# A change to a kernel

A Trainium2 kernel in Tile. Each change is traced through the code before it is run; then its result is given, and at the end why.

## The inputs

From the reference program:

~~~python
D_MODEL = 1024
BATCH = 1
SEQ = 512
DEPTH = 2
N_A = DEPTH // 2
N_B = DEPTH - N_A
MEM_LEN = 256
MEM_HEADS = 4
MEM_DH = D_MODEL // (2 * MEM_HEADS)
MEM_WIDTH = MEM_HEADS * MEM_DH
GLA_HEADS = 4
GLA_DV = D_MODEL // (2 * GLA_HEADS)
GLA_DK = GLA_DV // 2
GLA_QK = GLA_HEADS * GLA_DK
GLA_V = GLA_HEADS * GLA_DV
GLA_RANK = 16
GLA_TAU = 16.0
GLA_CHUNK = 64
NSA_HEADS = 8
NSA_GROUPS = 2
NSA_HPG = NSA_HEADS // NSA_GROUPS
NSA_DH = D_MODEL // (2 * NSA_HEADS)
NSA_WIDTH = NSA_HEADS * NSA_DH
KV_WIDTH = NSA_GROUPS * NSA_DH
CMP_BLOCK = 32
CMP_STRIDE = 16
CMP_HIDDEN = 256
SEL_BLOCK = 64
SEL_TOPN = 16
WINDOW = 512
Q_BLOCK = 128
FFN_DIM = ((8 * D_MODEL // 3 + 127) // 128) * 128
CONV_WIDTH = 3
EPS = 1e-6
A_PROJ = 2 * GLA_QK + 2 * GLA_V + GLA_RANK + MEM_WIDTH
B_PROJ = NSA_WIDTH + 3 * NSA_HEADS + MEM_WIDTH
SHARED_KV_PROJ = 6 * KV_WIDTH
F32 = jnp.float32
DEPTH_2 = 1
D_MIX = D_MODEL
SC_WIDTH = D_MIX // 4
SC_GROUPS = 4
SC_KERNEL = 3
GDN_WIDTH = D_MIX // 2
def setup_inputs(seed=0):
    out = dict(first_inputs(seed))
    for name, value in second_inputs(seed + 1).items():
        if name != "x":
            out[name + "_2"] = value
    return out
def setup_inputs(seed=0):
    import zlib
    import numpy as np
    out = dict(_drawn_inputs(seed))
    spreads = {}
    factors = {'g_mem': 8.0,
     'conv_b': 6.011,
     'a_b_alpha': 8.0,
     'a_g_head': 4.194,
     'g_kv': 8.0,
     'pe_k': 8.0,
     'w_norm_mix_2': 2.681,
     'w_gdn_norm_2': 28.567,
     'w_norm_ffn_2': 12.223,
     'w_norm_final_2': 7.743,
     'g_ffn': 3.217,
     'pe_v': 8.0}
    for name, (base, spread) in spreads.items():
        noise = np.random.default_rng([zlib.crc32(name.encode()), seed]).standard_normal(out[name].shape)
        drawn = base * np.exp(spread * noise) if base else spread * noise
        out[name] = __import__('jax').numpy.asarray(drawn.astype(out[name].dtype))
    for name, factor in factors.items():
        out[name] = (out[name] * factor).astype(out[name].dtype)
    return out
~~~

## The kernel

This version passes the check below. Parts that the changes do not touch are left out, as marked.

~~~python
import math
from contextlib import contextmanager
import numpy as np
import concourse.bacc as bacc
import concourse.bass as bass
import concourse.tile as tile
from concourse import mybir
from concourse.bass_utils import run_bass_kernel_spmd
F32 = mybir.dt.float32
F32R = mybir.dt.float32r
AF = mybir.ActivationFunctionType
ALU = mybir.AluOpType
AX = mybir.AxisListType
PSUM = bass.MemoryType.PSUM
P = 128
T = 512
D = 1024
KC = 8
FF = 2816
NJ = FF // P
EPS = 1e-6
CHUNKS = ((0, 6), (6, 12), (12, 17), (17, 22))
NEG = -1.0e30
def unit_list():
    u = []
    full = tuple(range(KC))
    def f(key, src, l, cols):
        u.append((key, src, l, full, cols, P))
    def t(key, src, l, cols):
        u.append((key + (0,), src, l, (0, 1, 2, 3), cols, len(cols)))
        u.append((key + (1,), src, l, (4, 5, 6, 7), cols, len(cols)))
# ... lines 32 to 83 left out
def unit_map():
    m, off = {}, 0
    for key, src, l, kcs, cols, width in unit_list():
        m[key] = (off, len(kcs), width)
        off += P * len(kcs) * width
    return m, off
VEC = (("gmix", 16), ("gffn", 16), ("gmem", 16), ("gkv", 8), ("gfin", 8), ("wn2", 8), ("wf2", 8),
       ("wfin2", 8), ("cw", 132), ("cb", 44), ("fc2", 132), ("sconv", 6), ("gconv", 48),
       ("ghead", 1), ("gdnn", 1), ("pek", 16), ("pev", 16), ("alog", 16), ("dtb", 16))
CST = (("ident", 128), ("masks", 1024), ("tri", 128), ("strict", 128), ("nlow", 128),
       ("nones", 128), ("negm", 128))
CPH = (("mlev", 1152), ("alibi", 512), ("cdist", 128), ("qsc", 4))
SMALL = (("walpha", 256), ("wck2", 128), ("wcv2", 128))
def offsets(spec):
    m, o = {}, 0
    for n, w in spec:
        m[n] = (o, w)
        o += w
    return m, o
def constants():
# ... lines 104 to 106 left out
    masks = np.zeros((P, 8, P))
    mlev = np.zeros((P, 9, P))
    for l in range(7):
        h = 64 >> l
        blk, up = i // (2 * h), (i // h) % 2
        masks[:, l] = (blk[:, None] == blk[None, :]) & (up[:, None] == 0) & (up[None, :] == 1)
        mid = blk * 2 * h + h
        a = i[:, None]
        hi = (a >= mid[None, :]) & (a <= i[None, :]) & (up[None, :] == 1)
        lo = (a > i[None, :]) & (a < mid[None, :]) & (up[None, :] == 0)
        mlev[:, l] = (hi | lo) / 16.0
    masks[:, 7] = np.eye(P)
    mlev[:, 7] = (i[:, None] <= i[None, :]) / 16.0
    mlev[:, 8] = (i[:, None] > i[None, :]) / 16.0
    c["masks"], c["mlev"] = masks.reshape(P, -1), mlev.reshape(P, -1)
    c["tri"] = i[:, None] <= i[None, :]
    c["strict"] = i[:, None] < i[None, :]
# ... lines 124 to 134 left out
    c["qsc"] = 0.125 * 2.0 ** (np.arange(4)[None, :] + 4 * (i[:, None] >= 64) + 1.0)
    cat = lambda spec: np.concatenate([np.asarray(c[n], np.float32).reshape(P, w) for n, w in spec], axis=1)
    return cat(CST), cat(CPH)
def layout(inp):
# ... lines 139 to 142 left out
    wp = np.zeros(total, np.float32)
    for key, src, l, kcs, cols, width in unit_list():
        w = x[src] if l is None else x[src][l]
        off = m[key][0]
        v = wp[off:off + P * len(kcs) * width].reshape(P, len(kcs), width)
        v[:, :, :len(cols)] = w.reshape(-1, P, w.shape[-1])[list(kcs)][:, :, cols].transpose(1, 0, 2)
    col = lambda a: np.asarray(a, np.float32).reshape(-1, P).T
    rep = lambda a: np.broadcast_to(np.tile(np.asarray(a, np.float32).reshape(-1), 4)[None, :], (P, 16))
    pe = lambda a: a.reshape(16, P).T
    vec = {"gmix": col(x["g_mix"]), "gffn": col(x["g_ffn"]), "gmem": col(x["g_mem"]), "gkv": col(x["g_kv"]),
# ... lines 153 to 156 left out
           "pev": pe(x["pe_v"]), "alog": rep(x["gdn_a_log_2"]), "dtb": rep(x["gdn_dt_bias_2"])}
    vec = np.concatenate([vec[n].reshape(P, w) for n, w in VEC], axis=1)
    wal = np.zeros((P, 256), np.float32)
    wal[:16] = x["a_w_alpha"][0]
    wal[16] = x["a_b_alpha"][0]
    w2 = lambda a: a.reshape(2, P, 64).transpose(1, 0, 2).reshape(P, P)
    small = np.concatenate([wal, w2(x["w_ck2"]), w2(x["w_cv2"])], axis=1)
    ck = lambda a: a.reshape(4, 4, P, 256).transpose(0, 2, 1, 3).reshape(4, P, 1024)
    wc1 = np.stack([ck(x["w_ck1"]), ck(x["w_cv1"])])
# ... lines 166 to 169 left out
    return {k: np.ascontiguousarray(v, dtype=np.float32) for k, v in out.items()}
class Net:
    def __init__(self, tc, ins, out):
        self.tc, self.nc, self.ins, self.out = tc, tc.nc, ins, out
        nc = self.nc
        self.V, self.A, self.G, self.PE = nc.vector, nc.scalar, nc.gpsimd, nc.tensor
        self.umap = unit_map()[0]
        self.voff, self.nv = offsets(VEC)
        self.coff, self.ncst = offsets(CST)
        self.n = 0
        self.flip = 0
        pool = lambda name, bufs, **k: tc.tile_pool(name=name, bufs=bufs, **k)
        self.pools = (pool("keep", 1), pool("wpool", 3), pool("xr", 16), pool("tiny", 6))
        self.stag, self.ptag = "s", "aux"
    def __enter__(self):
        self.keep, self.wpool, self.xr, self.tiny = [p.__enter__() for p in self.pools]
        return self
    def __exit__(self, *a):
        for p in reversed(self.pools):
            p.__exit__(*a)
    @contextmanager
    def phase(self, name, sbuf, psum):
        self.sbufs, self.pbufs = sbuf, psum
        with self.tc.tile_pool(name=name + "_s", bufs=1, reuse_waits="tile") as self.scr, \
                self.tc.tile_pool(name=name + "_p", bufs=1, space=PSUM, reuse_waits="tile") as self.ps:
            yield
    @contextmanager
    def stream(self, stag, ptag):
        old = self.stag, self.ptag
        self.stag, self.ptag = stag, ptag
        yield
        self.stag, self.ptag = old
    def on(self, stag, ptag, gen):
        it = iter(gen)
        while True:
            with self.stream(stag, ptag):
                try:
                    next(it)
                except StopIteration as e:
                    return e.value
            yield
    def name(self, s):
        self.n += 1
        return f"{s}{self.n}"
    def s(self, shape=(P, T), tag=None, bufs=None):
        tag = tag or self.stag
        return self.scr.tile(list(shape), F32, tag=tag, name=self.name(tag), bufs=bufs or self.sbufs[tag])
    def r(self, shape=(P, T), tag=None, bufs=None):
        return self.s(shape, tag, bufs).bitcast(F32R)
    def xsplit(self, src, gain):
        h = self.xr.tile([P, T], F32R, tag="xr", name=self.name("xh"))
        l = self.xr.tile([P, T], F32R, tag="xr", name=self.name("xl"))
        return self.split(src, gain, pair=(h, l))
    def t(self, shape, tag="t", bufs=None):
        tag = self.stag + tag
        return self.tiny.tile(list(shape), F32, tag=tag, name=self.name(tag), bufs=bufs)
    def p(self, shape=(P, T), tag=None):
        tag = tag or self.ptag
        return self.ps.tile(list(shape), F32, tag=tag, name=self.name(tag), bufs=self.pbufs[tag])
    def mm(self):
        return self.p(tag="mm")
    def v(self, name, i=0, n=1):
        o = self.voff[name][0] + i
        return self.vec[:, o:o + n]
    def c(self, name):
        o, w = self.coff[name]
        return self.cst[:, o:o + w]
    def phase_const(self, name):
        o, w = offsets(CPH)[0][name]
        t = self.s((P, w), "c_" + name, 1)
        self.nc.sync.dma_start(out=t, in_=self.ins["cph"][:, o:o + w])
        return t
    def setup(self):
        nc, sync = self.nc, self.nc.sync
        self.x = [self.keep.tile([P, T], F32, name=f"x{k}") for k in range(KC)]
        self.vec = self.keep.tile([P, self.nv], F32, name="vec")
        self.small = self.keep.tile([P, 512], F32, name="small")
        self.cst = self.keep.tile([P, self.ncst], F32, name="cst")
        sync.dma_start(out=self.vec, in_=self.ins["vec"])
        for k in range(KC):
            (sync if k % 2 else nc.scalar).dma_start(out=self.x[k], in_=self.ins["xT"][k])
        self.A.dma_start(out=self.cst, in_=self.ins["cst"])
        self.A.dma_start(out=self.small, in_=self.ins["small"])
        self.ident = self.c("ident")
        self.masks = self.c("masks").rearrange("p (l t) -> p l t", l=8)
        self.ones = self.keep.tile([P, 1], F32, name="ones")
        self.G.memset(self.ones, 1.0)
    def weights(self, *key):
        off, nk, width = self.umap[key]
        n = nk * width
        raw = self.wpool.tile([P, 1024], F32, tag="raw", name=self.name("raw"), bufs=4)
        hi = self.wpool.tile([P, 1024], F32R, tag="whi", name=self.name("whi"), bufs=3)
        lo = self.wpool.tile([P, 1024], F32R, tag="wlo", name=self.name("wlo"), bufs=3)
        self.nc.sync.dma_start(out=raw[:, :n], in_=self.ins["wp"][off:off + P * n].rearrange("(p n) -> p n", p=P))
        self.A.activation(out=hi[:, :n], in_=raw[:, :n], func=AF.Copy)
        self.V.tensor_tensor(out=lo[:, :n], in0=raw[:, :n], in1=hi[:, :n].bitcast(F32), op=ALU.subtract)
        view = lambda t: t[:, :n].rearrange("p (k w) -> p k w", k=nk)
        return view(hi), view(lo)
    def acc3(self, out, wh, wl, xh, xl, first, last):
        mm = self.PE.matmul
        mm(out=out, lhsT=wh, rhs=xh, start=first, stop=False)
        mm(out=out, lhsT=wh, rhs=xl, start=False, stop=False)
        mm(out=out, lhsT=wl, rhs=xh, start=False, stop=last)
    def proj(self, key, xs, n=T):
        wh, wl = self.weights(*key)
        ps = self.mm()
        nk = wh.shape[1]
        for k in range(nk):
            self.acc3(ps[:, :n], wh[:, k], wl[:, k], xs[k][0], xs[k][1], k == 0, k == nk - 1)
        return ps
    def proj_tok(self, key, xs, nt):
        ps = [self.p((P, 2, 256), tag="mm") for _ in range(nt // 2)]
# ... lines 282 to 295 left out
    def split(self, src, gain=None, n=T, lo_eng=None, pair=None):
        h, l = pair or (self.r()[:, :n], self.r()[:, :n])
        if gain is None:
            self.A.activation(out=h, in_=src, func=AF.Copy)
            (lo_eng or self.V).tensor_tensor(out=l, in0=src, in1=h.bitcast(F32), op=ALU.subtract)
        else:
            self.A.activation(out=h, in_=src, func=AF.Copy, scale=gain)
            self.V.scalar_tensor_tensor(out=l, in0=src, scalar=gain, in1=h.bitcast(F32), op0=ALU.mult,
                                        op1=ALU.subtract)
        return h, l
    def table(self):
        self.tc.keep_in_program_order(self.nc.scalar.preload_act_table_set("natural_log_exp_and_others"))
    def sigmoid(self, out, src):
        self.A.activation(out=out, in_=src, func=AF.Abs)
        self.A.activation(out=out, in_=out, func=AF.Exp, scale=-1.0)
        self.A.activation(out=out, in_=out, func=AF.Ln, bias=1.0)
        self.V.scalar_tensor_tensor(out=out, in0=src, scalar=0.0, in1=out, op0=ALU.min, op1=ALU.subtract)
        self.A.activation(out=out, in_=out, func=AF.Exp)
    def silu(self, x, eng=None):
        g = self.s(x.shape)
        self.sigmoid(g, x)
        (eng or self.V).tensor_tensor(out=x, in0=x, in1=g, op=ALU.mult)
    def rsqrt(self, src, shape, scale, eps):
        v, y, w = self.t(shape, "rs_v"), self.t(shape, "rs_y"), self.t(shape, "rs_w")
        self.V.tensor_scalar(out=v, in0=src, scalar1=scale, scalar2=eps, op0=ALU.mult, op1=ALU.add)
        self.A.activation(out=w, in_=v, func=AF.Ln)
        self.A.activation(out=y, in_=w, func=AF.Exp, scale=-0.5)
        self.V.tensor_tensor(out=w, in0=y, in1=y, op=ALU.mult)
        self.V.tensor_tensor(out=w, in0=w, in1=v, op=ALU.mult)
        self.V.tensor_scalar(out=w, in0=w, scalar1=-0.5, scalar2=1.5, op0=ALU.mult, op1=ALU.add)
        o = self.t(shape, "rs_o", bufs=8)
        self.V.tensor_tensor(out=o, in0=y, in1=w, op=ALU.mult)
        return o
    def bcast(self, cols, ps=None):
        ps = self.p() if ps is None else ps
        for t, c in enumerate(cols):
            self.PE.transpose(ps[:, t * P:(t + 1) * P], c.to_broadcast([P, P]), self.ident)
        return ps
    def square_sum(self, tiles, scales=None, n=T, adds=None):
        acc = None
# ... lines 336 to 347 left out
    def col_sum(self, acc, n=T):
        ps = self.p()
        for t in range(n // P):
            self.PE.matmul(out=ps[:, t:t + 1], lhsT=acc[:, t * P:(t + 1) * P], rhs=self.ones, start=True, stop=True)
        return ps[:, :n // P]
    def rstd(self, acc, n=T):
        return self.rsqrt(self.col_sum(acc, n), [P, n // P], 1.0 / D, EPS)
    def spread(self, rs, n=T):
        ps = self.bcast([rs[:, t:t + 1] for t in range(n // P)])
        R = self.s()[:, :n]
        self.V.tensor_copy(R, ps[:, :n])
        return R
    def row_rstd(self, sqs, scale, eps):
        n = len(sqs)
        ps = self.p()
        for i, q in enumerate(sqs):
            for t in range(4):
                self.PE.matmul(out=ps[:, t * n + i:t * n + i + 1], lhsT=q[:, t * P:(t + 1) * P], rhs=self.ones,
                               start=True, stop=True)
        return self.rsqrt(ps[:, :4 * n], [P, 4 * n], scale, eps)
    def stack(self, src, g, n=T):
        a, b = slice(64 * g, 64 * g + 64), slice(64 - 64 * g, 128 - 64 * g)
        o = self.r()[:, :n]
        self.A.activation(out=o[a], in_=src[a], func=AF.Copy)
        self.V.tensor_tensor(out=o[b], in0=src[a], in1=o[a].bitcast(F32), op=ALU.subtract)
        return o
    def twice(self, src, g, h, l):
        a, b = slice(64 * g, 64 * g + 64), slice(64 - 64 * g, 128 - 64 * g)
        self.A.activation(out=h[a], in_=src[a], func=AF.Copy)
        self.V.tensor_tensor(out=l[a], in0=src[a], in1=h[a].bitcast(F32), op=ALU.subtract)
        self.A.activation(out=h[b], in_=src[a], func=AF.Copy)
        self.V.tensor_copy(l[b], l[a].bitcast(F32))
    def mem_kv(self, l):
        M = 256
        xs = []
        acc = None
# ... lines 384 to 402 left out
        if l == 0:
            self.G.tensor_tensor(out=acc[:, :M], in0=acc[:, :M], in1=acc[:, M:], op=ALU.add)
            self.mem_rs = self.keep.tile([P, 2], F32, name="mem_rs")
            self.V.tensor_copy(self.mem_rs, self.rstd(acc, M))
            self.mem_R = self.keep.tile([P, M], F32, name="mem_R")
# ... lines 408 to 423 left out
    def mem_head(self, h, q, mk, mv):
        M = 256
        kT = mk[h // 2][:, h % 2]
        pt = [self.s(), self.s()]
        for half in range(2):
            ps = self.p((P, 2, M))
            mx, sm = self.t([P, 2], "mx"), self.t([P, 2], "sm")
            for i in range(2):
                t = 2 * half + i
                self.PE.matmul(out=ps[:, i], lhsT=q[:, t * P:(t + 1) * P], rhs=kT, start=True, stop=True)
            self.V.tensor_reduce(out=mx, in_=ps, axis=AX.X, op=ALU.max, negate=True)
            e = self.s((P, 2, M))
            for i in range(2):
# ... lines 437 to 446 left out
            for m in range(2):
                self.V.tensor_copy(pt[m][:, half * M:(half + 1) * M], pp[:, m])
        po = self.p()
        for m in range(2):
            self.PE.matmul(out=po, lhsT=mv[m][:, h * P:(h + 1) * P], rhs=pt[m], start=m == 0, stop=m == 1)
        return self.split(po)
    def mem_attend(self, l, name, xs, R):
        mk, mv = yield from self.mem_kv(l)
        out = []
        for h in range(4):
            ps = self.proj((name, h), xs)
            q = self.s()
            self.V.scalar_tensor_tensor(out=q, in0=ps, scalar=P ** -0.5, in1=R, op0=ALU.mult, op1=ALU.mult)
            yield
            out.append(self.mem_head(h, q, mk, mv))
            yield
        return out
    def gla(self, xs, R, rs):
        V, A, G, PE = self.V, self.A, self.G, self.PE
        ident = self.ident
        ps = self.proj(("galr",), xs)
        alr = self.s()[:32]
        G.memset(alr, 1.0)
        V.tensor_tensor(out=alr[:16], in0=ps[:16], in1=R[:16], op=ALU.mult)
        q, k = [], []
        for i in range(2):
            ps = self.proj(("gq", i), xs)
            q.append(self.s())
            V.scalar_tensor_tensor(out=q[i], in0=ps, scalar=0.125, in1=R, op0=ALU.mult, op1=ALU.mult)
            ps = self.proj(("gk", i), xs)
            k.append(self.s())
            V.tensor_tensor(out=k[i], in0=ps, in1=R, op=ALU.mult)
        la = []
        wal = self.small[:17, 0:256]
        for half in range(2):
# ... lines 482 to 490 left out
            h, lo = self.r((P, 2, 256)), self.r((P, 2, 256))
            A.activation(out=h, in_=e, func=AF.Copy)
            V.tensor_tensor(out=lo, in0=e, in1=h.bitcast(F32), op=ALU.subtract)
            la += [(h[:, i], lo[:, i]) for i in range(2)]
        ml = self.s((P, 9, P), "E").rearrange("p l t -> p (l t)")
        o, w = offsets(CPH)[0]["mlev"]
        self.nc.sync.dma_start(out=ml, in_=self.ins["cph"][:, o:o + w])
        mlev = self.scr.tile([P, 1152], F32R, tag="mlev", name="mlev", bufs=1)
        V.tensor_copy(mlev, ml)
        v = [self.s() for _ in range(4)]
        for i in range(2):
            pss = self.proj_tok(("gv", i), xs, 4)
            for t in range(4):
                A.activation(out=v[t][:, i * 256:(i + 1) * 256], in_=pss[t // 2][:, t % 2], func=AF.Copy,
                             scale=rs[:, t:t + 1])
        yield
        outs, rss = [], []
        for p in range(2):
            S = None
            po = [self.p(tag="acc") for _ in range(2)]
            for t in range(4):
                tok = slice(t * P, (t + 1) * P)
                E = self.s((P, 9, P), "E")
                el = self.t([P, 1], "el")
                for g in range(3):
                    ps = self.p((P, 3, P))
                    rhs = mlev[:, g * 384:(g + 1) * 384]
                    sl = slice(p * P, (p + 1) * P)
                    PE.matmul(out=ps, lhsT=la[t][0][:, sl], rhs=rhs, start=True, stop=False)
                    PE.matmul(out=ps, lhsT=la[t][1][:, sl], rhs=rhs, start=False, stop=True)
                    A.activation(out=E[:, 3 * g:3 * g + 3], in_=ps, func=AF.Exp)
                V.tensor_copy(el, E[:, 7, P - 1:])
                for l in range(7):
                    h = 64 >> l
                    f = lambda ap: ap.rearrange("p (b u h) -> p b u h", u=2, h=h)
                    e = f(E[:, l])
                    V.tensor_tensor(out=e[:, :, 1], in0=e[:, :, 1], in1=f(q[p][:, tok])[:, :, 1], op=ALU.mult)
                    G.tensor_tensor(out=e[:, :, 0], in0=e[:, :, 0], in1=f(k[p][:, tok])[:, :, 0], op=ALU.mult)
                V.tensor_tensor(out=E[:, 7], in0=E[:, 7], in1=q[p][:, tok], op=ALU.mult)
                V.tensor_tensor(out=E[:, 8], in0=E[:, 8], in1=k[p][:, tok], op=ALU.mult)
                for hh in range(2):
                    rows = slice(64 * hh, 64 * hh + 64)
                    hd = 2 * p + hh
                    am = self.s((P, 8, P), "am")
                    for g in range(2):
                        ps = self.p((P, 4, P))
                        for l in range(4):
                            lv = 4 * g + l
                            a, b = (E[rows, lv],) * 2 if lv < 7 else (k[p][rows, tok], q[p][rows, tok])
                            PE.matmul(out=ps[:, l], lhsT=a, rhs=b, start=True, stop=True)
                        V.tensor_tensor(out=am[:, 4 * g:4 * g + 4], in0=ps, in1=self.masks[:, 4 * g:4 * g + 4],
                                        op=ALU.mult)
                    G.tensor_tensor(out=am[:, 0:4], in0=am[:, 0:4], in1=am[:, 4:8], op=ALU.add)
                    G.tensor_tensor(out=am[:, 0:2], in0=am[:, 0:2], in1=am[:, 2:4], op=ALU.add)
                    G.tensor_tensor(out=am[:, 0], in0=am[:, 0], in1=am[:, 1], op=ALU.add)
                    o = po[hh][:, tok]
                    PE.matmul(out=o, lhsT=v[t][:, hd * P:(hd + 1) * P], rhs=am[:, 0], start=True, stop=S is None)
                    if S is not None:
                        PE.matmul(out=o, lhsT=S[rows], rhs=E[rows, 7], start=False, stop=True)
                if t == 3:
                    break
                pk = self.p((P, P))
                PE.transpose(pk, E[:, 8], ident)
                kt = self.s((P, P), "kt", 2)
                A.activation(out=kt, in_=pk, func=AF.Copy)
                pS = self.p((P, P))
                for hh in range(2):
                    rows = slice(64 * hh, 64 * hh + 64)
                    hd = 2 * p + hh
                    PE.matmul(out=pS[rows], lhsT=kt[:, rows], rhs=v[t][:, hd * P:(hd + 1) * P], start=True, stop=True)
                Sn = self.s((P, P), "S", 3)
                if S is None:
                    V.tensor_copy(Sn, pS)
                else:
                    V.scalar_tensor_tensor(out=Sn, in0=S, scalar=el, in1=pS, op0=ALU.mult, op1=ALU.add)
                S = Sn
                yield
            sqs = []
            for hh in range(2):
                o, sq = self.s(), self.s()
                A.activation(out=sq, in_=po[hh], func=AF.Square)
                V.tensor_copy(o, po[hh])
                outs.append(o)
                sqs.append(sq)
            rss.append(self.row_rstd(sqs, 1.0 / P, EPS))
            yield
        return outs, rss
    def gated_norm(self, outs, cols, gain, gates):
        cat = []
        for h in range(4):
            pb = self.bcast(cols[h])
            o = outs[h]
            self.V.scalar_tensor_tensor(out=o, in0=o, scalar=gain, in1=pb, op0=ALU.mult, op1=ALU.mult)
            self.V.tensor_tensor(out=o, in0=o, in1=gates[h], op=ALU.mult)
            cat.append(self.split(o, lo_eng=self.G))
        return cat
    def silu_gates(self, name, xs, R):
        out = []
        for i in range(4):
            ps = self.proj((name, i), xs)
            z = self.s()
            self.V.tensor_tensor(out=z, in0=ps, in1=R, op=ALU.mult)
            self.silu(z, self.G)
            out.append(z)
            yield
        return out
    def fill_a(self, xs, R):
        m = yield from self.mem_attend(0, "amq", xs, R)
        yield from self.add_proj("ao", 0, m)
        return (yield from self.silu_gates("gr", xs, R))
    def fill_b(self, xs, R):
        m = yield from self.mem_attend(1, "bmq", xs, R)
        yield from self.add_proj("bo", 0, m)
    def merge(self, *gens, rates=None):
        out, live = [None] * len(gens), list(range(len(gens)))
        while live:
            for i in list(live):
                for _ in range(rates[i] if rates else 1):
                    try:
                        next(gens[i])
                    except StopIteration as e:
                        out[i] = e.value
                        live.remove(i)
                        break
        return out
    def add_proj(self, name, part, cat, done=None):
        for u in range(4):
            wh, wl = self.weights(name, part, u)
            for i in range(2):
                o = 2 * u + i
                ps = self.mm()
                c = slice(i * P, (i + 1) * P)
                for k in range(4):
                    self.acc3(ps, wh[:, k, c], wl[:, k, c], cat[k][0], cat[k][1], k == 0, k == 3)
                self.V.tensor_tensor(out=self.x[o], in0=self.x[o], in1=ps, op=ALU.add)
                if done is not None:
                    done(o)
            yield
    def conv(self, src, taps, width, bias=None, out=None):
        V = self.V
        o = self.s() if out is None else out
        if bias is None:
            V.tensor_scalar(out=o, in0=src[:, 0:T], scalar1=taps(0), scalar2=None, op0=ALU.mult)
        else:
            V.tensor_scalar(out=o, in0=src[:, 0:T], scalar1=taps(0), scalar2=bias, op0=ALU.mult, op1=ALU.add)
        for j in range(1, width):
            V.scalar_tensor_tensor(out=o, in0=src[:, j:j + T], scalar=taps(j), in1=o, op0=ALU.mult, op1=ALU.add)
        return o
    def padded(self, ps, R, width):
        w = width - 1
        t = self.s((P, 520), "pad")
        self.G.memset(t[:, 0:w], 0.0)
        self.V.tensor_tensor(out=t[:, w:w + T], in0=ps, in1=R, op=ALU.mult)
        return t[:, :w + T]
    def ffn(self, b, xs, R, done):
        V, A, G = self.V, self.A, self.G
        def pair(j):
            pa = self.proj(("up", b, j, 0), xs)
            pad = self.padded(pa, R, 3)
            if b < 2:
                c = self.conv(pad, lambda i: self.v("cw", (3 * b + i) * NJ + j), 3, self.v("cb", b * NJ + j))
            else:
                c = self.conv(pad, lambda i: self.v("fc2", 2 * NJ * i + j), 3)
            A.activation(out=c, in_=c, func=AF.Silu)
            pb = self.proj(("up", b, j, 1), xs)
            if b < 2:
                G.tensor_tensor(out=c, in0=c, in1=R, op=ALU.mult)
                V.tensor_tensor(out=c, in0=pb, in1=c, op=ALU.mult)
            else:
                pad = self.padded(pb, R, 3)
                w = self.conv(pad, lambda i: self.v("fc2", 2 * NJ * i + NJ + j), 3)
                G.tensor_tensor(out=c, in0=c, in1=w, op=ALU.mult)
            return self.split(c, lo_eng=self.G)
        def down(ci, gs):
            for o in range(KC):
                ps = self.proj(("dn", b, ci, o), gs)
                V.tensor_tensor(out=self.x[o], in0=self.x[o], in1=ps, op=ALU.add)
                if ci == len(CHUNKS) - 1:
                    done(o)
        held = None
        for ci, (j0, j1) in enumerate(CHUNKS):
            gs = [pair(j0)]
            if held is not None:
                down(*held)
            gs += [pair(j) for j in range(j0 + 1, j1)]
            held = (ci, gs)
        down(*held)
    def feeder(self, gains, square=True, sq_scale=None):
        st = {"xs": [[] for _ in gains], "acc": None}
        def done(o):
            for i, g in enumerate(gains):
                st["xs"][i].append(self.xsplit(self.x[o], g(o)))
            if not square:
                return
            sq = self.s()
            if sq_scale is None:
                self.A.activation(out=sq, in_=self.x[o], func=AF.Square)
            else:
                self.A.activation(out=sq, in_=self.x[o], func=AF.Square, scale=sq_scale(o))
            if st["acc"] is None:
                st["acc"] = sq
            else:
                self.G.tensor_tensor(out=st["acc"], in0=st["acc"], in1=sq, op=ALU.add)
        return st, done
    def compress(self, kv):
        V, A, PE = self.V, self.A, self.PE
        flat = []
        for src, pe in zip(kv, ("pek", "pev")):
            F = [self.s((P, 8, 64)) for _ in range(2)]
# ... lines 700 to 710 left out
        for u in range(4):
            w = []
            for i in range(2):
                w.append(self.wpool.tile([P, 4, 256], F32, tag="raw", name=self.name("raw"), bufs=4))
# ... lines 715 to 720 left out
        hT = []
# ... lines 722 to 739 left out
    def nsa(self, xs, R, rs):
        V, A, G, PE = self.V, self.A, self.G, self.PE
# ... lines 742 to 762 left out
        VSW = self.s((P, 4, 256), "VSW")
# ... lines 764 to 781 left out
        VC = self.s((64, 64), "VC", 1)
        V.tensor_copy(VC, pv)
        yield
        ps = self.proj(("gl",), xs)
        glr = self.s()
        V.tensor_tensor(out=glr[:24], in0=ps[:24], in1=R[:24], op=ALU.mult)
# ... lines 788 to 790 left out
        gates = self.s((P, 4, 8, 3), "gates", 1)
# ... lines 792 to 794 left out
        def scores(j, Q, qt):
# ... lines 796 to 834 left out
            return ec, es
        def values(qt, ec, es, po):
            tok = slice(qt * P, qt * P + P)
            pt = self.p((64, P), "tp")
# ... lines 839 to 860 left out
        for j in range(4):
# ... lines 862 to 864 left out
            Q = [self.stack(t, hh) for hh in range(2)]
# ... lines 866 to 893 left out
    def stick(self, xs, R, rs):
        V, A, G, PE = self.V, self.A, self.G, self.PE
        low = self.keep.tile([P, 2, P], F32R, name="low")
# ... lines 897 to 955 left out
    def gdn_gates(self, xs, R):
        V, A, PE = self.V, self.A, self.PE
        ps = self.proj(("gab",), xs)
        row = self.s()
        V.tensor_tensor(out=row[:8], in0=ps[:8], in1=R[:8], op=ALU.mult)
# ... lines 961 to 963 left out
        k = lambda n: self.keep.tile([P, 16], F32, name=n)
        f = lambda ap: ap.rearrange("p (c h) -> p c h", c=4)
        x, g, e, beta = k("g_x"), k("g_g"), k("g_e"), k("g_beta")
        V.tensor_tensor(out=f(x), in0=pt[:, :, 0:4], in1=f(self.v("dtb", 0, 16)), op=ALU.add)
        A.activation(out=e, in_=x, func=AF.Abs)
        A.activation(out=e, in_=e, func=AF.Exp, scale=-1.0)
        A.activation(out=e, in_=e, func=AF.Ln, bias=1.0)
        V.scalar_tensor_tensor(out=x, in0=x, scalar=0.0, in1=e, op0=ALU.max, op1=ALU.add)
        A.activation(out=g, in_=self.v("alog", 0, 16), func=AF.Exp)
        V.scalar_tensor_tensor(out=g, in0=x, scalar=-1.0, in1=g, op0=ALU.mult, op1=ALU.mult)
# ... lines 974 to 977 left out
        PE.matmul(out=pc[:, 0], lhsT=self.c("tri"), rhs=g, start=True, stop=True)
        PE.matmul(out=pc[:, 1], lhsT=self.c("nones"), rhs=g, start=True, stop=True)
        Gc, nG, eG, tot, tail = k("g_c"), k("g_n"), k("g_eg"), k("g_tot"), k("g_tail")
        V.tensor_copy(Gc, pc[:, 0])
        V.tensor_scalar(out=nG, in0=pc[:, 0], scalar1=-1.0, scalar2=None, op0=ALU.mult)
        V.scalar_tensor_tensor(out=tail, in0=pc[:, 1], scalar=-1.0, in1=nG, op0=ALU.mult, op1=ALU.add)
        A.activation(out=tail, in_=tail, func=AF.Exp)
        A.activation(out=tot, in_=pc[:, 1], func=AF.Exp, scale=-1.0)
        A.activation(out=eG, in_=Gc, func=AF.Exp)
        V.tensor_tensor(out=eG, in0=eG, in1=beta, op=ALU.mult)
        return Gc, nG, eG, tot, tail, beta
    def gdn_head(self, h, xs, R, gt):
        V, A, G, PE = self.V, self.A, self.G, self.PE
# ... lines 991 to 1003 left out
        sq = []
# ... lines 1005 to 1008 left out
        rs = self.row_rstd(sq, 1.0, EPS)
        yield
        pb = self.bcast([rs[:, 2 * t:2 * t + 1] for t in range(4)])
        V.scalar_tensor_tensor(out=q, in0=q, scalar=P ** -0.5, in1=pb, op0=ALU.mult, op1=ALU.mult)
        pb = self.bcast([rs[:, 2 * t + 1:2 * t + 2] for t in range(4)])
        V.tensor_tensor(out=k, in0=k, in1=pb, op=ALU.mult)
        pb = self.bcast([col(beta, c) for c in range(4)])
        kb = self.s()
        V.tensor_tensor(out=kb, in0=k, in1=pb, op=ALU.mult)
        pg = self.bcast([col(Gc, c) for c in range(4)])
        DT, eg = self.s(), self.s()
        A.activation(out=eg, in_=pg, func=AF.Exp)
# ... lines 1021 to 1024 left out
        A.activation(out=DT, in_=DT, func=AF.Exp)
        yield
        hf = lambda: [self.s((P, 256), "h") for _ in range(2)]
        U, AT = hf(), self.s()
        ps = self.p()
# ... lines 1030 to 1036 left out
        two = lambda f: [f(slice(c * P, c * P + P)) for c in range(2)]
        W = hf()
# ... lines 1039 to 1042 left out
        tok = []
# ... lines 1044 to 1063 left out
        kt, vt = tok
        Wb, wT = hf(), hf()
        row = lambda a, i: a[:, h::4][:, 2 * i:2 * i + 2].unsqueeze(2).to_broadcast([P, 2, P])
        for i in range(2):
            V.tensor_tensor(out=c2(Wb[i]), in0=c2(W[i]), in1=row(beta, i), op=ALU.mult)
            G.tensor_tensor(out=c2(W[i]), in0=c2(W[i]), in1=row(beG, i), op=ALU.mult)
            pw = self.p((P, 256))
            two(lambda s: PE.matmul(out=pw[:, s], lhsT=kt[:, 256 * i + s.start:256 * i + s.stop], rhs=W[i][:, s],
                                    start=True, stop=True))
            A.activation(out=wT[i], in_=pw, func=AF.Copy, scale=-1.0)
        yield
        S = None
        po = self.p(tag="acc")
        for c in range(4):
            s = slice(c * P, c * P + P)
            s2 = slice(c % 2 * P, c % 2 * P + P)
            pn = self.p((P, P))
            PE.matmul(out=pn, lhsT=Wb[c // 2][:, s2], rhs=vt[:, s], start=True, stop=S is None)
            if S is not None:
                PE.matmul(out=pn, lhsT=wT[c // 2][:, s2], rhs=S, start=False, stop=True)
            vn = self.s((P, P), "vn")
            V.tensor_copy(vn, pn)
            if c < 3:
                vs = self.s((P, P), "vn")
                A.activation(out=vs, in_=pn, func=AF.Copy, scale=col(tail, c))
            yield
            if c < 3:
                pS = self.p((P, P))
                PE.matmul(out=pS, lhsT=kt[:, s], rhs=vs, start=True, stop=True)
                Sn = self.s((P, P), "S")
                if S is None:
                    V.tensor_copy(Sn, pS)
                else:
                    V.scalar_tensor_tensor(out=Sn, in0=S, scalar=col(tot, c), in1=pS, op0=ALU.mult, op1=ALU.add)
            PE.matmul(out=po[:, s], lhsT=vn, rhs=AT[:, s], start=True, stop=S is None)
            if S is not None:
                PE.matmul(out=po[:, s], lhsT=S, rhs=eg[:, s], start=False, stop=True)
            S = Sn
            yield
        o, sq = self.s(), self.s()
        A.activation(out=sq, in_=po, func=AF.Square)
        V.tensor_copy(o, po)
        rs = self.row_rstd([sq], 1.0 / P, EPS)
        return o, [rs[:, t:t + 1] for t in range(4)]
    def gdn_rest(self, k, v, q, eg, DT, AT, out):
        four = lambda f: [f(slice(c * P, c * P + P)) for c in range(4)]
        ps = self.p()
        four(lambda sl: self.PE.matmul(out=ps[:, sl], lhsT=k[:, sl], rhs=q[:, sl], start=True, stop=True))
        self.V.tensor_tensor(out=AT, in0=ps, in1=DT, op=ALU.mult)
        self.G.tensor_tensor(out=eg, in0=eg, in1=q, op=ALU.mult)
        yield
        for a in (k, v):
            ps = self.p()
            four(lambda sl: self.PE.transpose(ps[:, sl], a[:, sl], self.ident))
            out.append(self.s())
            self.A.activation(out=out[-1], in_=ps, func=AF.Copy)
            yield
    def heads(self, xs, R, gt, lag):
# ... lines 1122 to 1130 left out
                        live.discard(h)
            tick += 1
            yield
        return out
    def fill_c(self, xs, R, rs):
        a = yield from self.stick(xs, R, rs)
        b = yield from self.short_conv(xs, R)
        yield from self.add_proj("mo", 0, b + a)
        return (yield from self.silu_gates("dz", xs, R))
    def run(self):
        V = self.V
        seq = lambda g: self.merge(g)[0]
        with self.phase("a", {"s": 22, "f": 15, "E": 3, "am": 2}, {"mm": 3, "aux": 3, "acc": 2}):
            self.setup()
            self.table()
            st, done = self.feeder([lambda o: self.v("gmix", o)])
            for o in range(KC):
                done(o)
            xs = st["xs"][0]
            rs = self.rstd(st["acc"])
            R = self.spread(rs)
            (outs, rss), gates = self.merge(self.gla(xs, R, rs), self.on("f", "mm", self.fill_a(xs, R)), rates=(1, 3))
            cols = [[rss[h // 2][:, 2 * t + h % 2:2 * t + h % 2 + 1] for t in range(4)] for h in range(4)]
            cat = self.gated_norm(outs, cols, self.v("ghead"), gates)
            st, done = self.feeder([lambda o: self.v("gffn", o)])
            seq(self.add_proj("ao", 1, cat, done))
            rs = self.rstd(st["acc"])
        ffn = {"s": 44, "pad": 4}, {"mm": 6, "aux": 2}
        with self.phase("af", *ffn):
            R = self.spread(rs)
            xs = st["xs"][0]
            st, done = self.feeder([lambda o: self.v("gmix", 8 + o)])
            self.ffn(0, xs, R, done)
            self.table()
            rs = self.rstd(st["acc"])
        with self.phase("b", {"s": 29, "f": 13, "KS": 4, "VSW": 1, "hT": 3},
                        {"mm": 2, "S": 2, "tp": 2, "acc": 1, "aux": 1}):
            R = self.spread(rs)
            xs = st["xs"][0]
            ocat, _ = self.merge(self.nsa(xs, R, rs), self.on("f", "mm", self.fill_b(xs, R)), rates=(1, 1))
            st, done = self.feeder([lambda o: self.v("gffn", 8 + o)])
            seq(self.add_proj("bo", 1, ocat, done))
            rs = self.rstd(st["acc"])
        with self.phase("bf", *ffn):
            R = self.spread(rs)
            gw = self.t([P, 8], "gw", 1)
            V.tensor_tensor(out=gw, in0=self.v("gfin", 0, 8), in1=self.v("wn2", 0, 8), op=ALU.mult)
            xs = st["xs"][0]
            st, done0 = self.feeder([lambda o: gw[:, o:o + 1]])
            st2, done1 = self.feeder([], sq_scale=lambda o: self.v("gfin", o))
            def both(o):
                done0(o)
                done1(o)
# ... lines 1184 to 1189 left out
            V.tensor_tensor(out=t1, in0=t1, in1=ss, op=ALU.mult)
            r2 = self.rsqrt(t1, [P, 4], 1.0 / D, EPS)
            V.tensor_tensor(out=t2, in0=r1, in1=r2, op=ALU.mult)
        sb = {"s": 16, "f": 11, "pad": 3, "sv": 4, "vn": 4, "S": 2, "h": 16}
        for j in range(4):
            sb.update({f"e{j}": 1, f"z{j}": 1, f"m{j}": 2})
        with self.phase("c", sb, {"mm": 3, "aux": 3, "acc": 1, "sacc": 1}):
            R1 = self.spread(r1)
            R = self.spread(t2)
# ... lines 1199 to 1202 left out
            gt = self.gdn_gates(xs, R)
            heads, gates = self.merge(self.heads(xs, R, gt, (0, 10, 20, 30)),
                                      self.on("f", "mm", self.fill_c(xs, R, t2)), rates=(1, 1))
            gcat = self.gated_norm([a[0] for a in heads], [a[1] for a in heads], self.v("gdnn"), gates)
            st, done = self.feeder([lambda o: self.v("wf2", o)])
            seq(self.add_proj("mo", 1, gcat, done))
            rs = self.rstd(st["acc"])
        with self.phase("cf", *ffn):
            R = self.spread(rs)
# ... lines 1212 to 1215 left out
            R = self.spread(self.rstd(st["acc"]))
# ... lines 1217 to 1221 left out
def body(tc, ins, out):
    with Net(tc, ins, out) as net:
        net.run()
def kernel(**inputs):
    arrays = layout(inputs)
    nc = bacc.Bacc("TRN2", target_bir_lowering=False, num_devices=1)
    ins = {n: nc.dram_tensor(n, a.shape, mybir.dt.from_np(a.dtype), kind="ExternalInput").ap()
           for n, a in arrays.items()}
    out = nc.dram_tensor("yT", (KC, P, T), F32, kind="ExternalOutput").ap()
    with tile.TileContext(nc) as tc:
        body(tc, ins, out)
    r = run_bass_kernel_spmd(nc, [arrays], core_ids=[0])
    return np.ascontiguousarray(np.asarray(r.results[0]["yT"]).reshape(D, T).T)[None]
~~~

## The check

Each version is built for the chip and then run in the instruction-level simulator with its race detector on. The run must end, and the outputs must be finite and agree with the reference within bounds. A version can fail by a data race, a semaphore race, a deadlock, NaN or inf, wrong values, a read of memory that it has not written, or a refusal by the build. The simulator fills memory that was never written with NaN and refuses most reads of bytes that still belong to an earlier tile. Tile gives a tile its slot at its first write; tiles of one tag take their slots in the order in which the code first writes them, while other ready work may be reordered; a deadlock over slots is found when the kernel is built. The race detector takes semaphore waits and drains, with what follows from them, as order. Queue order serves between TensorE's matmuls and transposes, except in the row-tile case below; on another engine it does not order a compute instruction's write after an earlier compute instruction's read, whatever the distance. It also counts as data races, when nothing orders them, two engines on one PSUM bank and 32-partition quadrant, reads included; two matmuls from different row tiles of one tiling mode into one bank and quadrant; and two Pool instructions in which different Q7 cores both read or both write the same 16 partitions, the cores being counted from each operand's start partition. A wait on an engine's compute instruction covers its earlier compute instructions. Most reads of SBUF or PSUM bytes last written under another tensor's name are refused, padding included.

## Change 1, to the kernel above

~~~diff
--- before.py
+++ after.py
@@ -179,7 +179,7 @@
         self.n = 0
         self.flip = 0
         pool = lambda name, bufs, **k: tc.tile_pool(name=name, bufs=bufs, **k)
-        self.pools = (pool("keep", 1), pool("wpool", 3), pool("xr", 16), pool("tiny", 6))
+        self.pools = (pool("keep", 1), pool("wpool", 3), pool("xr", 16), pool("tiny", 4))
         self.stag, self.ptag = "s", "aux"
     def __enter__(self):
         self.keep, self.wpool, self.xr, self.tiny = [p.__enter__() for p in self.pools]
@@ -504,12 +504,13 @@
                 A.activation(out=v[t][:, i * 256:(i + 1) * 256], in_=pss[t // 2][:, t % 2], func=AF.Copy,
                              scale=rs[:, t:t + 1])
         yield
-        outs, rss = [], []
-        for p in range(2):
-            S = None
-            po = [self.p(tag="acc") for _ in range(2)]
-            for t in range(4):
-                tok = slice(t * P, (t + 1) * P)
+        S = [None, None]
+        out = self.s((P, 4, T), "go")
+        for t in range(4):
+            tok = slice(t * P, (t + 1) * P)
+            po = [self.p((P, 2, P), "acc") for _ in range(2)]
+            Es, els = [], []
+            for p in range(2):
                 E = self.s((P, 9, P), "E")
                 el = self.t([P, 1], "el")
                 for g in range(3):
@@ -528,53 +529,53 @@
                     G.tensor_tensor(out=e[:, :, 0], in0=e[:, :, 0], in1=f(k[p][:, tok])[:, :, 0], op=ALU.mult)
                 V.tensor_tensor(out=E[:, 7], in0=E[:, 7], in1=q[p][:, tok], op=ALU.mult)
                 V.tensor_tensor(out=E[:, 8], in0=E[:, 8], in1=k[p][:, tok], op=ALU.mult)
-                for hh in range(2):
-                    rows = slice(64 * hh, 64 * hh + 64)
-                    hd = 2 * p + hh
-                    am = self.s((P, 8, P), "am")
-                    for g in range(2):
-                        ps = self.p((P, 4, P))
-                        for l in range(4):
-                            lv = 4 * g + l
-                            a, b = (E[rows, lv],) * 2 if lv < 7 else (k[p][rows, tok], q[p][rows, tok])
-                            PE.matmul(out=ps[:, l], lhsT=a, rhs=b, start=True, stop=True)
-                        V.tensor_tensor(out=am[:, 4 * g:4 * g + 4], in0=ps, in1=self.masks[:, 4 * g:4 * g + 4],
-                                        op=ALU.mult)
-                    G.tensor_tensor(out=am[:, 0:4], in0=am[:, 0:4], in1=am[:, 4:8], op=ALU.add)
-                    G.tensor_tensor(out=am[:, 0:2], in0=am[:, 0:2], in1=am[:, 2:4], op=ALU.add)
-                    G.tensor_tensor(out=am[:, 0], in0=am[:, 0], in1=am[:, 1], op=ALU.add)
-                    o = po[hh][:, tok]
-                    PE.matmul(out=o, lhsT=v[t][:, hd * P:(hd + 1) * P], rhs=am[:, 0], start=True, stop=S is None)
-                    if S is not None:
-                        PE.matmul(out=o, lhsT=S[rows], rhs=E[rows, 7], start=False, stop=True)
-                if t == 3:
-                    break
+                Es.append(E)
+                els.append(el)
+                yield
+            for hd in range(4):
+                p, hh = divmod(hd, 2)
+                E = Es[p]
+                rows = slice(64 * hh, 64 * hh + 64)
+                am = self.s((P, 8, P), "am")
+                for g in range(2):
+                    ps = self.p((P, 4, P))
+                    for l in range(4):
+                        lv = 4 * g + l
+                        a, b = (E[rows, lv],) * 2 if lv < 7 else (k[p][rows, tok], q[p][rows, tok])
+                        PE.matmul(out=ps[:, l], lhsT=a, rhs=b, start=True, stop=True)
+                    V.tensor_tensor(out=am[:, 4 * g:4 * g + 4], in0=ps, in1=self.masks[:, 4 * g:4 * g + 4], op=ALU.mult)
+                at = self.s((P, P), "at")
+                V.tensor_reduce(out=at, in_=am.rearrange("p l t -> p t l"), axis=AX.X, op=ALU.add)
+                o = po[hh][:, p]
+                PE.matmul(out=o, lhsT=v[t][:, hd * P:(hd + 1) * P], rhs=at, start=True, stop=t == 0)
+                if t:
+                    PE.matmul(out=o, lhsT=S[p][rows], rhs=E[rows, 7], start=False, stop=True)
+                if hh == 0 or t == 3:
+                    continue
                 pk = self.p((P, P))
                 PE.transpose(pk, E[:, 8], ident)
-                kt = self.s((P, P), "kt", 2)
+                kt = self.s((P, P), "kt")
                 A.activation(out=kt, in_=pk, func=AF.Copy)
                 pS = self.p((P, P))
-                for hh in range(2):
-                    rows = slice(64 * hh, 64 * hh + 64)
-                    hd = 2 * p + hh
-                    PE.matmul(out=pS[rows], lhsT=kt[:, rows], rhs=v[t][:, hd * P:(hd + 1) * P], start=True, stop=True)
-                Sn = self.s((P, P), "S", 3)
-                if S is None:
+                for i in range(2):
+                    PE.matmul(out=pS[64 * i:64 * i + 64], lhsT=kt[:, 64 * i:64 * i + 64],
+                              rhs=v[t][:, (2 * p + i) * P:(2 * p + i + 1) * P], start=True, stop=True)
+                Sn = self.s((P, P), "S")
+                if t == 0:
                     V.tensor_copy(Sn, pS)
                 else:
-                    V.scalar_tensor_tensor(out=Sn, in0=S, scalar=el, in1=pS, op0=ALU.mult, op1=ALU.add)
-                S = Sn
+                    V.scalar_tensor_tensor(out=Sn, in0=S[p], scalar=els[p], in1=pS, op0=ALU.mult, op1=ALU.add)
+                S[p] = Sn
                 yield
-            sqs = []
             for hh in range(2):
-                o, sq = self.s(), self.s()
-                A.activation(out=sq, in_=po[hh], func=AF.Square)
-                V.tensor_copy(o, po[hh])
-                outs.append(o)
-                sqs.append(sq)
-            rss.append(self.row_rstd(sqs, 1.0 / P, EPS))
-            yield
-        return outs, rss
+                A.activation(out=out[:, hh::2, tok], in_=po[hh], func=AF.Copy)
+        sqs = []
+        for h in range(4):
+            sq = self.s()
+            A.activation(out=sq, in_=out[:, h], func=AF.Square)
+            sqs.append(sq)
+        rs = self.row_rstd(sqs, 1.0 / P, EPS)
+        return [out[:, h] for h in range(4)], [[rs[:, 4 * t + h:4 * t + h + 1] for t in range(4)] for h in range(4)]
     def gated_norm(self, outs, cols, gain, gates):
         cat = []
         for h in range(4):
@@ -1140,7 +1141,7 @@
     def run(self):
         V = self.V
         seq = lambda g: self.merge(g)[0]
-        with self.phase("a", {"s": 22, "f": 15, "E": 3, "am": 2}, {"mm": 3, "aux": 3, "acc": 2}):
+        with self.phase("a", {"s": 18, "f": 14, "E": 3, "am": 2, "go": 1, "at": 2, "kt": 2, "S": 4}, {"mm": 3, "aux": 3, "acc": 2}):
             self.setup()
             self.table()
             st, done = self.feeder([lambda o: self.v("gmix", o)])
@@ -1149,8 +1150,7 @@
             xs = st["xs"][0]
             rs = self.rstd(st["acc"])
             R = self.spread(rs)
-            (outs, rss), gates = self.merge(self.gla(xs, R, rs), self.on("f", "mm", self.fill_a(xs, R)), rates=(1, 3))
-            cols = [[rss[h // 2][:, 2 * t + h % 2:2 * t + h % 2 + 1] for t in range(4)] for h in range(4)]
+            (outs, cols), gates = self.merge(self.gla(xs, R, rs), self.on("f", "mm", self.fill_a(xs, R)), rates=(1, 1))
             cat = self.gated_norm(outs, cols, self.v("ghead"), gates)
             st, done = self.feeder([lambda o: self.v("gffn", o)])
             seq(self.add_proj("ao", 1, cat, done))
@@ -1163,11 +1163,11 @@
             self.ffn(0, xs, R, done)
             self.table()
             rs = self.rstd(st["acc"])
-        with self.phase("b", {"s": 29, "f": 13, "KS": 4, "VSW": 1, "hT": 3},
+        with self.phase("b", {"s": 28, "f": 13, "KS": 4, "VSW": 1, "hT": 3},
                         {"mm": 2, "S": 2, "tp": 2, "acc": 1, "aux": 1}):
             R = self.spread(rs)
             xs = st["xs"][0]
-            ocat, _ = self.merge(self.nsa(xs, R, rs), self.on("f", "mm", self.fill_b(xs, R)), rates=(1, 1))
+            ocat, _ = self.merge(self.nsa(xs, R, rs), self.on("f", "mm", self.fill_b(xs, R)), rates=(2, 3))
             st, done = self.feeder([lambda o: self.v("gffn", 8 + o)])
             seq(self.add_proj("bo", 1, ocat, done))
             rs = self.rstd(st["acc"])
~~~

### Trace

1. Hunks in order.
- `tiny` pool depth 6 to 4: every `self.t` tag without its own `bufs` (in the printed lines `el`, `mx`, `sm`, `rs_v/y/w`).
- `gla` loops swapped to `t` outer, `p` inner. New `out` (tag `go`, [128,4,512]); `po` becomes two [128,2,128] `acc` tiles per `t`; `Es`, `els` hold two tiles each.
- Head loop over `hd`: three GpSimd adds become `tensor_reduce` into `at`; `po[hh][:, p]`; state update on odd `hd`; `kt` and `S` take depths from the phase table.
- Evacuation into `out[:, hh::2, tok]`; four `sq`; one `row_rstd` with n=4; `cols` built in `gla`.
- Phase a: `s` 22 to 18, `f` 15 to 14, new `go` 1, `at` 2, `kt` 2, `S` 3 to 4; rates (1,1).
- Phase b: `s` 29 to 28; rates (2,3).

2. State order. Does head `hh=1` see the old state? At t=1, hd=0 (p=0, rows 0:64) reads `S[0][0:64]` and hits `continue`. hd=1 reads `S[0][64:128]`, and only afterwards `S[p] = Sn`. hd=2,3 do the same with `S[1]`. At t=0, `stop=t == 0`, no state matmul, and `Sn` is a copy of `pS`. At t=3 `continue` skips the update. Both heads read the state of chunk t-1, as before, and `els[p]` is copied from `E[:, 7, P - 1:]` before `E[:, 7]` is multiplied by q.

3. Written bits in `po`. `po[0]` gets hd=0 (columns 0:128, start, then accumulate), then hd=2 (columns 128:256). The Trainium skill, page "PSUM — Partial Sum Buffer", says a first matmul clears bits over the bank, not data. hd=0's group is complete before hd=2 starts, as matmuls run in program order, so its sums survive.

4. Row tiles in `po`. Could two row tiles write one bank? `po[0]` receives state matmuls with rows 0:64 only (hd=0,2), `po[1]` rows 64:128 only (hd=1,3). The index `po[hh]` keeps each row tile in its own tile and bank. `pS[64 * i:64 * i + 64]` contracts over 128 rows into disjoint quadrants.

5. Indices. `out[:, hh::2, tok]` is heads hh and hh+2; `po[hh][:, p]` is head 2p+hh: p=0 gives hh, p=1 gives hh+2. Shapes are [128,2,128] on both sides. `row_rstd` writes column `t * n + i` with n=4, and the return reads `4 * t + h`. The loops t=0..3, hh=0..1 cover all of `out` before the Square reads. `am.rearrange("p l t -> p t l")` keeps the partition in dim 0 with steps 1 and 128 inside a 1024-element row; VectorE reduces the innermost 8 levels in fp32, all written by g=0,1. `at` is fp32 like `v[t]`.

6. Small tags. `E` (3): `ml` is released after the `mlev` copy; two are live per t; at t+1 the second needs E(t,0) free, whose last reader is at hd=1 of t, earlier in code. `el` (4): two per t. `S` (4): at the write of S0(t), S0(t-1) and S1(t-1) are live, three in all. `acc` (2): the pair of t+1 waits for the ScalarE copies of t, which depend on nothing later. `rsqrt` uses one tile per tag, `rs_o` keeps `bufs=8`. `mx`, `sm`: two per head. Other `self.t` users without their own `bufs` are left out.

7. SBUF in phase a, per partition. Before: s 44 + f 30 + E 13.5 + am 8 + mlev 4.5 + kt 1 + S 1.5 = 102.5 KiB. After: 36 + 28 + 13.5 + 8 + 4.5 + go 8 + at 1 + kt 1 + S 2 = 102 KiB. The total shrinks. PSUM remains 3+3+2 banks.

8. Tag `s`, 18 slots, in `gla`. Long-lived: R, q×2, k×2, `la` 4 tiles, v×4 = 13. The feeder's squares and `alr` die earlier. Four `sq` at the end give 17 at most, and q, k, `la`, v die at t=3. The temporaries of lines 482–490 are left out. Afterwards `gated_norm` holds 8 split tiles, the feeder 2–3, and R: under 18.

9. Tag `f`, 14 slots. `mem_attend` keeps 8 split tiles until `add_proj("ao", 0, m)`. At head 3: 6 kept, q, `pt`×2, `e`, new pair: 12, with q, `e` and `pt` dead once `po` is complete. `mk`, `mv` and lines 437–446 are left out, so the peak cannot be formed. `silu_gates` holds 4 plus one temporary after `m` dies.

10. Tag `mm`, 3 slots, shared by both streams. `fill_a` runs with ptag `mm`; in `mem_head`, `ps`, `pp`, `po` are each consumed within one segment. `gla` uses `mm` only before its first `yield`. In the printed lines no PSUM tile of `mm` is held across a `yield`. `po` is held across yields, but on `acc`, which only `gla` uses.

11. Rates. `gla` now yields 1 + 4×2 + 3×2 = 15 times; `fill_a` yields 8 + 4 + 4 plus those of `mem_kv`. With (1,1) the tail of `fill_a` follows `gla`. `weights` tiles (`raw`, `whi`, `wlo`) are consumed within a segment in `proj` and `add_proj`. `xr`: 16 tiles of `xs` are last read by `silu_gates`, written in code before the next feeder. `add_proj("ao", 0)` updates `self.x[o]` after the first feeder's reads, ordered by Tile.

12. Phase b. `s` 28 and the rates (2,3) act on `nsa` and `compress`, which are largely left out; the live count cannot be formed. `mm` has 2 slots there, shared by both streams; `fill_b` releases its own per step 10. The two generators allocate from separate `s` and `f` tags, and the `s` tile `R`, which both read, has its last read in `nsa` at either rate, so the new interleaving alters neither count.

13. Engine neighbours. The removed GpSimd adds leave only the `e[:, :, 0]` products on GpSimd, all operands starting at partition 0. ScalarE alone reads `po`, after the matmuls, under Tile's bank tracking. `out` keeps one name through `gated_norm`'s in-place writes.

14. Weighing. No printed line gives a fault. The riskiest new access is the pair of groups sharing a `po` bank, closed by `o = po[hh][:, p]` and sequential groups. The remaining risk is a slot deadlock at build from `f` 14, `s` 18 or `s` 28, whose deciding lines are left out. The forecast is a pass, with deadlock the likeliest alternative.

Verdict before the run: it passes the check (chance of passing: 66 in 100).

### Result

The version passed the check.

## Why change 1 passed

A near version failed with a data race:

~~~text
PsumBankConflict: PSUM bank conflict (core 0): PE WRITE(acc162_948) and the earlier PE WRITE(acc162_948) both use PSUM bank 7, partitions 0-31, and nothing orders them: the earlier instruction is PE instruction #614 and engine PE is only synchronized with PE instructions through #608. PSUM collision: two Tensor Engine matmuls from different row tiles (stationary operands at SBUF partitions 0 and 64, tiling mode 64x128) write the same PSUM bank quadrant (partitions 0-127 and 0-127) without ordering. The PE array runs different row tiles of one tiling mode concurrently; on trn2 this is NRT error 1004 (PSUM_COLLISION) at 4 or more fp32 columns per matmul and silently wrong sums at 1-2 columns.
[cut]
~~~

From that version to this one:

~~~diff
--- before.py
+++ after.py
@@ -509,5 +509,5 @@
         for t in range(4):
             tok = slice(t * P, (t + 1) * P)
-            po = self.p((P, 4, P), "acc")
+            po = [self.p((P, 2, P), "acc") for _ in range(2)]
             Es, els = [], []
             for p in range(2):
@@ -547,5 +547,5 @@
                 at = self.s((P, P), "at")
                 V.tensor_reduce(out=at, in_=am.rearrange("p l t -> p t l"), axis=AX.X, op=ALU.add)
-                o = po[:, hd]
+                o = po[hh][:, p]
                 PE.matmul(out=o, lhsT=v[t][:, hd * P:(hd + 1) * P], rhs=at, start=True, stop=t == 0)
                 if t:
@@ -568,5 +568,6 @@
                 S[p] = Sn
                 yield
-            A.activation(out=out[:, :, tok], in_=po, func=AF.Copy)
+            for hh in range(2):
+                A.activation(out=out[:, hh::2, tok], in_=po[hh], func=AF.Copy)
         sqs = []
         for h in range(4):
~~~

The weakest place is the PSUM accumulator `po` in the new head loop. From t=1 each head ends with `PE.matmul(out=o, lhsT=S[p][rows], rhs=E[rows, 7], start=False, stop=True)`, a 64-row matmul whose stationary operand starts at partition 0 for hh=0 and at partition 64 for hh=1. The deciding rule is in the message, and the Trainium skill, page "PSUM — Partial Sum Buffer", agrees: matmuls from different row tiles of one tiling mode may not write one bank and quadrant without synchronisation. TensorE queue order does not supply it.

The near version used `po = self.p((P, 4, P), "acc")`: 4 × 128 × 4 = 2048 bytes per partition, one bank for all four heads, addressed by `po[:, hd]`. The message shows two PE writes to `acc162_948` in bank 7, stationary operands at partitions 0 and 64, mode 64x128. Only the state matmuls write `po` with a 64-row stationary operand, so the two are state matmuls of an even and an odd head; the heads are not named.

This version allocates `po = [self.p((P, 2, P), "acc") for _ in range(2)]` and writes `o = po[hh][:, p]`. Two live tiles occupy separate banks, so heads 0 and 2 (rows 0:64) share one, and heads 1 and 3 (rows 64:128) the other. The original kernel was protected the same way, by `po[hh][:, tok]`. On the chip: not run.

The trace in hindsight. Step 4 decided it, naming the hazard that the near version met and closing it with `po[hh]`. Step 14 cited the right line but stressed the two accumulation groups in a bank, not the row tiles.

Step 13 holds for the chunk loop alone: `G.memset(alr, 1.0)` in `gla` and `self.silu(z, self.G)` in `silu_gates` also stay on GpSimd.

Steps 6, 8, 9, 10 and 12 rested partly on left-out lines (`gla`, `mem_kv`, `mem_head`, `nsa`, `compress`) and said so. The result settles those doubts: the build found no slot deadlock with `tiny` at 4, `s` at 18, `f` at 14, or `s` at 28 under rates (2,3).

To carry over. When a loop reordering regroups heads into PSUM accumulator tiles, list for each tile the start partitions of the 64-row matmuls that write it; matmuls of one tiling mode from rows 0:64 and 64:128 may not write one bank and quadrant without an order beyond the TensorE queue, and separate tiles, as `po[hh]` gives, avoid that.
